# A change to a kernel

A Trainium2 kernel in raw Bass. Each change is traced through the code before it is run; then its result is given, and at the end why.

## The inputs

From the reference program:

~~~python
D_MODEL = 1024
BATCH = 1
SEQ = 128
DEPTH = 1
DEC_BATCH = 1
DEC_SEQ = 1024
PAST_LEN = 128
GRID_W = 64
GLA_HEADS = 4
GLA_KEY = D_MODEL // 2
GLA_VAL = D_MODEL
GLA_DK = GLA_KEY // GLA_HEADS
GLA_DV = GLA_VAL // GLA_HEADS
GATE_RANK = 16
GLA_TAU = 16.0
GLA_CHUNK = 64
S5_WIDTH = D_MODEL
S5_GROUP = 16
S5_GROUPS = S5_WIDTH // S5_GROUP
S5_STATE = 64
S5_CHUNK = 128
LRU_WIDTH = 3 * D_MODEL // 2
LRU_BLOCK = 128
LRU_BLOCKS = LRU_WIDTH // LRU_BLOCK
LRU_CONV = 4
LRU_C = 8.0
MLP_HIDDEN = 4 * D_MODEL
ALPHA = (2.0 * DEPTH) ** 0.25
BETA = (8.0 * DEPTH) ** -0.25
IN_WIDTHS = (GLA_KEY, GLA_KEY, GLA_VAL, GLA_VAL, 2 * GATE_RANK, S5_WIDTH, LRU_WIDTH, LRU_WIDTH, 3 * D_MODEL)
IN_COLS = sum(IN_WIDTHS)
kernel_name = "hybrid_gla_s5_rglru_flow_step"
F32 = jnp.float32
~~~

The reference program's inputs, by name, type and shape:

~~~text
x_prompt: float32 [1, 128, 1024]
x_sample: float32 [1, 1024, 1024]
state_gla: float32 [1, 1, 2, 4, 128, 256]
state_s5_re: float32 [1, 1, 2, 64, 64]
state_s5_im: float32 [1, 1, 2, 64, 64]
state_lru: float32 [1, 1, 2, 1536]
c: float32 [1, 1024]
c_ctx: float32 [1024]
w_ada: float32 [1, 1024, 6144]
b_ada: float32 [1, 6144]
w_in: float32 [1, 1024, 10272]
gla_w_gate: float32 [1, 2, 16, 512]
gla_b_gate: float32 [1, 2, 512]
gla_norm_g: float32 [1, 1024]
s5_lam_re: float32 [1, 2, 64, 64]
s5_lam_im: float32 [1, 2, 64, 64]
s5_log_step: float32 [1, 2, 64]
s5_b_re: float32 [1, 64, 64, 16]
s5_b_im: float32 [1, 64, 64, 16]
s5_c_re: float32 [1, 64, 16, 64]
s5_c_im: float32 [1, 64, 16, 64]
s5_d: float32 [1, 1024]
s5_w_glu: float32 [1, 1024, 1024]
lru_conv_w: float32 [1, 4, 1536]
lru_conv_b: float32 [1, 1536]
lru_w_a: float32 [1, 2, 12, 128, 128]
lru_b_a: float32 [1, 2, 1536]
lru_w_i: float32 [1, 2, 12, 128, 128]
lru_b_i: float32 [1, 2, 1536]
lru_lam: float32 [1, 2, 1536]
w_br_gla: float32 [1, 1024, 1024]
w_br_s5: float32 [1, 1024, 1024]
w_br_lru: float32 [1, 1536, 1024]
w_out: float32 [1, 1024, 1024]
ln1_g: float32 [1, 1024]
ln1_b: float32 [1, 1024]
ln2_g: float32 [1, 1024]
ln2_b: float32 [1, 1024]
w_mlp_in: float32 [1, 1024, 4096]
w_mlp_out: float32 [1, 4096, 1024]
~~~

## The kernel

This version passes the check below. Parts that the changes do not touch are left out, as marked.

~~~python
from contextlib import ExitStack
import numpy as np
import concourse.bass as bass
from concourse import mybir
F32 = mybir.dt.float32
F32R = mybir.dt.float32r
I32 = mybir.dt.int32
ALU = mybir.AluOpType
ACT = mybir.ActivationFunctionType
P = 128
D = 1024
KD = D // P
TC = 128
TS = 1024
T = TC + TS
NB = 3
BW = T // NB
GRID_W = 64
ROWS = TS // GRID_W
# ... lines 20 to 26 left out
GCH = 64
NPAIR = T // P
# ... lines 29 to 36 stand in the diff
XCW = LXW - CONV + 1
XCS = LXS - LXC
# ... lines 39 to 41 left out
SCH = 8
NCH = T // SCH
NCC = TC // SCH
# ... lines 45 to 48 left out
UW = 1024
# ... lines 50 to 52 left out
class Chain:
    def __init__(self, eng, sem, i=0, per=0):
        self.eng, self.sem, self.base, self.per, self.n = eng, sem, i * per, per, 0
    def mark(self, ins):
        ins.then_inc(self.sem, 1)
        self.n += 1
    def sync(self):
        self.eng.wait_ge(self.sem, self.base + self.n)
    def __call__(self, ins):
        self.mark(ins)
        self.sync()
    def end(self):
        assert self.n == self.per, (self.n, self.per)
def move(dve, out, in_):
    return dve.tensor_scalar(out, in_, 1.0, None, ALU.mult)
def grid_table(pos_r, pos_c, k):
    if k < KD // 2:
        return pos_r[:, k, :].unsqueeze(2).to_broadcast([P, ROWS, GRID_W])
    return pos_c[:, k - KD // 2, :].unsqueeze(1).to_broadcast([P, ROWS, GRID_W])
def rev(ap):
    return ap[:, ::-1]
class Core:
    def __init__(self, nc, ctx, dram):
        self.nc, self.ctx, self.dram = nc, ctx, dram
        self.zero = ctx.enter_context(nc.sbuf_tensor("zero", [P, 1], F32))[:, 0:1]
        self.psum = ctx.enter_context(nc.psum_tensor("bank", [P, 8 * 512], F32))
        self.bank = [self.psum[:, i * 512:(i + 1) * 512] for i in range(8)]
        self.stage, self.sems = 1, []
    def sem(self, name):
        self.sems.append(self.nc.alloc_semaphore(name=f"stage{self.stage}_{name}"))
        return self.sems[-1]
    def end_stage(self):
# ... lines 85 to 87 left out
class Stream:
    def __init__(self, core, ctx, name, raw_width=UW):
        nc = core.nc
        self.core = core
        self.memory = ctx.enter_context(nc.sbuf_tensor(f"{name}_raw", [P, 2 * raw_width], F32))
        self.raw = [self.memory[:, s * raw_width:s * raw_width + UW] for s in range(2)]
        self.hi = [ctx.enter_context(nc.sbuf_tensor(f"{name}_hi{s}", [P, UW], F32R)) for s in range(2)]
        self.lo = [ctx.enter_context(nc.sbuf_tensor(f"{name}_lo{s}", [P, UW], F32R)) for s in range(2)]
        self.raw_in = [core.sem(f"{name}_raw_in{s}") for s in range(2)]
        self.hi_done = core.sem(f"{name}_hi_done")
# ... lines 98 to 108 left out
    def split(self, pool, u, par, q, groups_before, width=UW, used=None):
# ... lines 110 to 118 left out
        pool.tensor_tensor(self.lo[par][:, w], self.raw[par][:, w], self.hi[par][:, w].bitcast(F32),
                           ALU.subtract).then_inc(self.split_done, 1)
    def split_hi(self, act, u, par, q, used):
# ... lines 122 to 124 left out
        act.activation(self.hi[par][:], self.raw[par], ACT.Copy).then_inc(self.hi_done, 1)
    def split_lo(self, pool, u, par):
        pool.wait_ge(self.hi_done, u + 1)
        pool.tensor_tensor(self.lo[par][:], self.raw[par], self.hi[par][:].bitcast(F32),
                           ALU.subtract).then_inc(self.split_done, 1)
    def project(self, pe, u, par, q, rhi, rlo, set_=None, nk=KD, k0=0, wait_split=True, start=True, stop=True,
# ... lines 131 to 134 left out
        for b in range(NB):
# ... lines 136 to 140 left out
            for k in range(nk):
                w = slice((k0 + k) * P, (k0 + k + 1) * P)
                for n, (wt, r) in enumerate(((self.hi, rhi), (self.hi, rlo), (self.lo, rhi))):
# ... lines 144 to 233 stand in the diff
        def sb(name, shape, dt=F32):
            return ctx.enter_context(nc.sbuf_tensor(name, shape, dt))
        def sem(name):
            return core.sem(name)
        S = Stream(core, ctx, "lru")
        lw_raw = sb("lw_raw", [P, 4 * P])
# ... lines 240 to 252 stand in the diff
        xc_hi = sb("xc_hi", [P, T], F32R)
        xc_lo = sb("xc_lo", [P, T], F32R)
        rt = [sb(f"rt{d}", [P, T]) for d in range(2)]
        it = [sb(f"it{d}", [P, T]) for d in range(2)]
        at = [sb(f"at{d}", [P, T]) for d in range(2)]
# ... lines 258 to 272 stand in the diff
                sync.sem_inc(S.split_done, 2)
                def load_x(i):
# ... lines 275 to 279 left out
                def load_gates(i):
                    if i < LBLK:
                        if i:
# ... lines 283 to 302 stand in the diff
                load_gates(1)
                load_ada(1)
# ... lines 305 to 315 left out
            @block.gpsimd
            def _(pool):
# ... lines 318 to 324 stand in the diff
                gates_lo(0)
                S.split_lo(pool, 2, 0)
                for i in range(LBLK):
                    if i + 1 < LBLK:
                        S.split_lo(pool, 2 * i + 3, 1)
                    if i + 2 < LBLK:
                        S.split_lo(pool, 2 * i + 4, 0)
                    if i + 1 < LBLK:
# ... lines 333 to 340 stand in the diff
                        w = slice(k * P, (k + 1) * P)
# ... lines 342 to 357 stand in the diff
                        pe.wait_ge(xl_done, i + 1)
                    for g in range(first, first + count):
                        n = GN * i + g
                        w = slice((g // NB) * P, (g // NB + 1) * P)
                        cols = slice(g % NB * BW, (g % NB + 1) * BW)
                        if n >= 3:
                            pe.wait_ge(g_free, n - 2)
                        out = core.bank[5 + g % 3][:, 0:BW]
# ... lines 366 to 387 stand in the diff
                            x_band(i + 1, b)
                        gates(i, 4 * b, 4)
# ... lines 390 to 396 stand in the diff
                    if u < 2 * LBLK:
                        if u >= 2:
                            act.wait_ge(x_mm if u % 2 == 0 else y_mm, NB * (u // 2))
                        S.split_hi(act, u, u % 2, u // 2, None)
                def gates_hi(i):
                    if i < LBLK:
                        act.wait_ge(lw_in, 16 * i + 16)
                        if i:
                            act.wait_ge(g_mm, GN * i)
                        act.activation(lw_hi[:], lw_raw[:], ACT.Copy).then_inc(lw_hi_done, 1)
                def evac_x(i, b):
                    if b == 0 and i:
                        act.wait_ge(conv_done, i)
                    act.wait_ge(x_mm, NB * i + b + 1)
                    src = core.bank[(NB * i + b) % 2]
                    if b == 0:
                        act.activation(lx[:, LXC:LXC + TC], src[:, 0:TC], ACT.Copy)
                        ins = act.activation(lx[:, LXS:LXS + BW - TC], src[:, TC:BW], ACT.Copy)
                    else:
                        c0 = LXS + b * BW - TC
                        ins = act.activation(lx[:, c0:c0 + BW], src[:, 0:BW], ACT.Copy)
                    ins.then_inc(x_free, 1)
# ... lines 419 to 431 left out
                def sigmoids(i, first, count):
                    for g in range(first, first + count):
# ... lines 434 to 439 left out
                        act.wait_ge(g_mm, GN * i + g + 1)
                        act.activation(dst[:, b * BW:(b + 1) * BW], core.bank[5 + g % 3][:, 0:BW], ACT.Sigmoid,
                                       bias=params[:, i, col:col + 1]).then_inc(g_free, 1)
                def decays(i):
                    act.wait_ge(g_free, GN * (i + 1))
                    if i:
                        act.wait_ge(y_done, i)
                    for d in range(2):
                        act.activation(at[d][:], rt[d][:], ACT.Exp, scale=params[:, i, PC_NEG + d:PC_NEG + d + 1])
                        act.activation(ht[d][:], rt[d][:], ACT.Exp,
                                       scale=params[:, i, PC_NEG2 + d:PC_NEG2 + d + 1]).then_inc(act_s, 1)
                    for d in range(2):
                        act.wait_ge(act_s, 2 * i + d + 1)
                        act.activation(rt[d][:], rt[d][:], ACT.Tanh,
                                       scale=params[:, i, PC_C + d:PC_C + d + 1]).then_inc(tanh_done, 1)
                def roots(i):
# ... lines 456 to 470 stand in the diff
                high_part(0)
                evac_y(0)
                for i in range(LBLK):
# ... lines 474 to 479 left out
                    unit_hi(2 * i + 4)
                    gates_hi(i + 1)
                    if i == 0:
                        act.wait_ge(c_done, 1)
                    decays(i)
                    if i + 1 < LBLK:
                        high_part(i + 1)
# ... lines 487 to 495 stand in the diff
                st = Chain(dve, dve_s)
                def coefficients():
                    dve.wait_ge(z_done, 2)
                    lam = params[:, :, PC_C:PC_C + 2]
                    st(dve.tensor_scalar(s1[:], z[:], 2.0, None, ALU.add))
# ... lines 501 to 513 left out
                    dve.sem_inc(c_done, 1)
                def convolve(i):
                    x = xc[i % 2]
                    dve.wait_ge(x_free, NB * (i + 1))
                    st(dve.tensor_scalar(x[:], lx[:, 0:XCW], params[:, i, PC_W:PC_W + 1], params[:, i, PC_B:PC_B + 1],
                                         ALU.mult, ALU.add))
                    for n in (1, 2, 3):
                        ins = dve.scalar_tensor_tensor(x[:], lx[:, n:n + XCW], params[:, i, PC_W + n:PC_W + n + 1], x[:],
# ... lines 522 to 535 left out
                def squares(i):
                    for d in range(2):
                        dve.wait_ge(tanh_done, 2 * i + d + 1)
                        dve.scalar_tensor_tensor(ht[d][:], ht[d][:], 1.0, rt[d][:], ALU.add, ALU.mult).then_inc(s_done, 1)
                def scans(i):
                    for d in range(2):
# ... lines 542 to 551 left out
                        dve.sem_inc(dir_done, 1)
                def combine(i):
                    for d, at_t in ((0, TC - 1), (1, 0)):
                        st.mark(dve.tensor_copy(fin[:, d, i:i + 1], ht[d][:, at_t:at_t + 1]))
                    if i:
                        dve.wait_ge(y_out, 16 * i)
# ... lines 558 to 563 stand in the diff
                coefficients()
                for i in range(LBLK):
# ... lines 566 to 570 left out
                    if i + 1 < LBLK:
# ... lines 572 to 581 stand in the diff
def gla(core, hhi, hlo):
    nc, dram = core.nc, core.dram
    with ExitStack() as ctx:
        ctx.callback(core.end_stage)
        def sb(name, shape, dt=F32):
            return ctx.enter_context(nc.sbuf_tensor(name, shape, dt))
        def sem(name):
            return core.sem(name)
# ... lines 590 to 672 left out
            def _(pool):
                pool.memset(ones[:], 1.0 / DV).then_inc(const_done, 1)
                pool.memset(eps[:], 1e-5).then_inc(const_done, 1)
                for d in range(2):
                    for s in range(2):
                        pool.memset(probs[d][s][:], 0.0).then_inc(const_done, 1)
                S.split(pool, 0, 0, 0, -3)
                with pool.Fori(0, HEADS) as h:
                    for j in range(UPH):
                        u, par, q_ = unit(h, j)
                        S.split(pool, u, par, q_, 3 * u - 3)
# ... lines 684 to 905 left out
LAGS = SCH + 1
KW = SCH * S5I
def s5_and_gates(core, hhi, hlo):
    nc, dram = core.nc, core.dram
    with ExitStack() as ctx:
        ctx.callback(core.end_stage)
        def sb(name, shape, dt=F32):
            return ctx.enter_context(nc.sbuf_tensor(name, shape, dt))
        def sem(name):
            return core.sem(name)
# ... lines 916 to 936 left out
            def tmp_sb(name, shape):
                return early.enter_context(nc.sbuf_tensor(name, shape, F32))
# ... lines 939 to 1158 left out
                def band(n):
                    u, b = divmod(n, NB)
                    par = u % 2
                    if b == 0:
                        pe.wait_ge(S.split_done, u + 3)
                    if n >= 2:
                        pe.wait_ge(band_free, n - 1)
                    out = core.bank[n % 2][:, 0:BW]
                    cols = slice(b * BW, (b + 1) * BW)
                    for k in range(KD):
                        w = slice(k * P, (k + 1) * P)
                        for x, (wts, r) in enumerate(((S.hi, hhi), (S.hi, hlo), (S.lo, hhi))):
                            mm = pe.matmul(out, wts[par][:, w], r[:, k, cols],
                                           start=(k == 0 and x == 0), stop=(k == KD - 1 and x == 2))
                    mm.then_inc(band_done, 1)
# ... lines 1174 to 1583 left out
    nc, dram = core.nc, core.dram
    with ExitStack() as ctx:
        ctx.callback(core.end_stage)
        def sb(name, shape, dt=F32):
            return ctx.enter_context(nc.sbuf_tensor(name, shape, dt))
        def sem(name):
            return core.sem(name)
# ... lines 1591 to 1601 left out
        pos_r = sb("mrg_pos_r", [P, KD // 2, ROWS])
        pos_c = sb("mrg_pos_c", [P, KD // 2, GRID_W])
        pos_in, pos_done = sem("pos_in"), sem("pos_done")
        gt = [sb(f"gt{s}", [P, T]) for s in range(2)]
        (used, filled, hi_f, glu_done, mix_done, dve_s, merged_done) = (
            sem(n) for n in ("used", "filled", "hi_f", "glu_done", "mix_done", "dve_s", "merged_done"))
# ... lines 1608 to 1847 left out
def layer_norm(core, x, xsum, gain, bias, name, store=None):
    nc, dram = core.nc, core.dram
    with ExitStack() as ctx:
        ctx.callback(core.end_stage)
        def sb(n, shape, dt=F32):
            return ctx.enter_context(nc.sbuf_tensor(f"{name}_{n}", shape, dt))
        def sem(n):
            return core.sem(f"{name}_{n}")
        ones = sb("ones", [P, P])
        eps = sb("eps", [P, 1])
        g, be = sb("g", [P, KD]), sb("b", [P, KD])
# ... lines 1859 to 1861 left out
        const_done, g_in, mean_mm, cent_done, sq_done, qs_done, var_mm, sd_done, norm_done, dve_s, out_done, y_out = (
            sem(n) for n in ("const_done", "g_in", "mean_mm", "cent_done", "sq_done", "qs_done", "var_mm", "sd_done", "norm_done", "dve_s",
                             "out_done", "y_out"))
        with nc.Block() as block:
            @block.gpsimd
            def _(pool):
                pool.memset(ones[:], 1.0 / D).then_inc(const_done, 1)
                pool.memset(eps[:], LN_EPS).then_inc(const_done, 1)
            @block.sync
            def _(sync):
                sync.dma_start(g[:], dram[gain]).then_inc(g_in, 16)
                sync.dma_start(be[:], dram[bias]).then_inc(g_in, 16)
                if store is not None:
                    for b in range(NB):
                        sync.wait_ge(out_done, KD * (b + 1))
                        cols = slice(b * BW, (b + 1) * BW)
                        sync.dma_start(dram[store].rearrange("k p t -> p k t")[:, :, cols], x[:, :, cols]).then_inc(y_out, 16)
                    sync.wait_ge(y_out, 16 * NB)
            @block.tensor
            def _(pe):
                pe.wait_ge(const_done, 2)
                for b in range(NB):
                    pe.matmul(core.bank[b][:, 0:BW], ones[:], xsum[:, b * BW:(b + 1) * BW],
                              start=True, stop=True).then_inc(mean_mm, 1)
                for b in range(NB):
                    pe.wait_ge(qs_done, b + 1)
                    pe.matmul(core.bank[3 + b][:, 0:BW], ones[:], qs[b][:], start=True, stop=True).then_inc(var_mm, 1)
            @block.scalar
            def _(act):
                act.wait_ge(const_done, 2)
                for b in range(NB):
                    act.wait_ge(cent_done, b + 1)
                    act.activation(sq[b][:], x[:, :, b * BW:(b + 1) * BW], ACT.Square).then_inc(sq_done, 1)
                act.wait_ge(g_in, 32)
                for b in range(NB):
                    act.wait_ge(var_mm, b + 1)
                    act.activation(sd[b][:], core.bank[3 + b][:, 0:BW], ACT.Sqrt, bias=eps[:, 0:1]).then_inc(sd_done, 1)
                for b in range(NB):
                    act.wait_ge(norm_done, b + 1)
                    for k in range(KD):
                        xk = x[:, k, b * BW:(b + 1) * BW]
                        act.activation(xk, xk, ACT.Identity, scale=g[:, k:k + 1], bias=be[:, k:k + 1]).then_inc(out_done, 1)
# ... lines 1904 to 1920 left out
def mlp(core, mod, x1, xsum):
    nc, dram = core.nc, core.dram
    with ExitStack() as ctx:
        ctx.callback(core.end_stage)
        def sb(name, shape, dt=F32):
            return ctx.enter_context(nc.sbuf_tensor(name, shape, dt))
        def sem(name):
            return core.sem(name)
# ... lines 1929 to 1931 left out
        hhi = sb("h2hi", [P, KD, T], F32R)
        hlo = sb("h2lo", [P, KD, T], F32R)
# ... lines 1934 to 1937 left out
        (h_done, hi_done, lo_done, scaled, ahi_done, alo_done, alo_free, dve_s) = (
            sem(n) for n in ("h_done", "hi_done", "lo_done", "scaled", "ahi_done", "alo_done", "alo_free", "mlp_dve"))
# ... lines 1940 to 1943 left out
        with nc.Block() as block:
            @block.sync
            def _(sync):
                S.prime(sync)
                sync.sem_inc(alo_free, 2 * NB)
                sync.sem_inc(out_free[0], NB)
                sync.sem_inc(out_free[1], NB)
                with sync.Fori(0, NHG) as i:
                    for j in range(UG):
                        u = UG * i + j
                        S.load(sync, u, j % 2, dram["mlp_units"][bass.ds(u, 1)].rearrange("a p n -> (a p) n"))
            @block.gpsimd
            def _(pool):
                with pool.Fori(0, NHG) as i:
                    for j in range(UG):
                        before = cum(j - 2) if j >= 2 else (cum(UG + j - 2) - GPG)
                        S.split(pool, UG * i + j, j % 2, UG // 2 * i + j // 2, GPG * i + before)
            @block.tensor
            def _(pe):
                with pe.Fori(0, NHG) as i:
# ... lines 1964 to 1979 left out
                    for j in range(HG, UG):
                        pe.wait_ge(S.split_done, UG * i + j + 3)
                        for e in range(2):
# ... lines 1983 to 1987 left out
                            for k in range(HG):
# ... lines 1989 to 1991 left out
                                for b in range(NB):
                                    out = core.bank[3 * e + b][:, 0:BW]
                                    cols = slice(b * BW, (b + 1) * BW)
                                    for n, (wt, r) in enumerate(((S.hi, ahi), (S.hi, alo), (S.lo, ahi))):
                                        mm = pe.matmul(out, wt[j % 2][:, w], r[:, k, cols], start=(k == 0 and n == 0),
# ... lines 1997 to 2000 left out
            def _(act):
                for k in range(KD):
                    act.wait_ge(h_done, k + 1)
                    act.activation(hhi[:, k, :], rl[k % 2][:], ACT.Copy).then_inc(hi_done, 1)
                act.wait_ge(lo_done, KD)
                with act.Fori(0, NHG) as i:
                    for j in range(HG):
                        for b in range(NB):
                            cols = slice(b * BW, (b + 1) * BW)
                            act.wait_ge(S.proj_done, GPG * i + NB * j + b + 1 + PROJ0)
                            act.wait_ge(alo_free, NB * HG * i + NB * j + b + 1)
                            act.activation(rl[j % 2][:, cols], core.bank[3 * (j % 2) + b][:, 0:BW], ACT.Relu).then_inc(S.bank_free[j % 2], 1)
                            act.wait_ge(S.bank_free[j % 2], 3 + NB * (HG // 2 * i + j // 2) + b + 1)
                            act.activation(ahi[:, j, cols], rl[j % 2][:, cols], ACT.Square).then_inc(ahi_done, 1)
            @block.vector
            def _(dve):
                for k in range(KD + 1):
                    if k < KD:
                        if k >= 2:
                            dve.wait_ge(lo_done, k - 1)
                        for c, cols in ((0, slice(0, TC)), (1, slice(TC, T))):
                            ins = dve.tensor_scalar(rl[k % 2][:, cols], x1[:, k, cols], mod[:, 4 * KD + k, c:c + 1],
# ... lines 2023 to 2032 left out
                with dve.Fori(0, NHG) as i:
                    st = Chain(dve, dve_s, i, PER)
                    su = Chain(dve, sum_s, i, KD)
                    for j in range(HG):
                        for b in range(NB):
# ... lines 2038 to 2043 left out
                            dve.sem_inc(alo_free, 1)
                    st.end()
                    for m in range(KD):
                        par = m % 2
                        for b in range(NB):
                            bk = core.bank[3 * par + b]
                            dve.wait_ge(S.proj_done, GPG * i + NB * HG + NB * m + b + 1 + PROJ0)
                            c0 = b * BW
                            if b == 0:
                                dve.scalar_tensor_tensor(x1[:, m, 0:TC], bk[:, 0:TC], mod[:, 5 * KD + m, 0:1], x1[:, m, 0:TC],
                                                         ALU.mult, ALU.add)
                                c0 = TC
                            dve.scalar_tensor_tensor(x1[:, m, c0:(b + 1) * BW], bk[:, c0 - b * BW:BW],
                                                     mod[:, 5 * KD + m, 1:2], x1[:, m, c0:(b + 1) * BW],
                                                     ALU.mult, ALU.add).then_inc(out_free[par], 1)
                        dve.wait_ge(out_free[par], NB * KD // 2 * i + NB * (m // 2) + 2 * NB)
                        if m == 0:
                            su(move(dve, xsum[:], x1[:, 0, :]))
                        else:
                            su(dve.tensor_tensor(xsum[:], xsum[:], x1[:, m, :], ALU.add))
                    su.end()
def build(nc, dram):
# ... lines 2066 to 2077 stand in the diff
        xsum = ctx.enter_context(nc.sbuf_tensor("xsum", [P, T], F32))
        merge(core, mod, x1, xsum)
        layer_norm(core, x1, xsum, "ln1_g", "ln1_b", "ln1")
        mlp(core, mod, x1, xsum)
        layer_norm(core, x1, xsum, "ln2_g", "ln2_b", "ln2", store="y")
def units(w, tiles):
    k, m = w.shape
    return np.ascontiguousarray(w.reshape(k // P, P, m // P, P).transpose(2, 1, 0, 3)).reshape(m // P, P, k)[tiles]
def tables():
# ... lines 2087 to 2096 left out
    return {"pos_r": table(ROWS), "pos_c": table(GRID_W), "keep": keep, "ident": np.eye(P, dtype=np.float32)}
def layout(a):
    f = {n: np.asarray(v) for n, v in a.items()}
    cols = np.cumsum((0, 512, 512, 1024, 1024, 32, 1024, 1536, 1536, 3072))
    w_in = f["w_in"][0]
    part = [w_in[:, cols[n]:cols[n + 1]] for n in range(9)]
    q, k, v, r, glr, u, lx, ly, gates = part
# ... lines 2104 to 2110 stand in the diff
    out["lru_units"] = np.stack([ulx, uly], axis=1).reshape(2 * LBLK, P, UW)
    wa, wi = f["lru_w_a"][0], f["lru_w_i"][0]
    out["lru_w"] = np.ascontiguousarray(np.stack([wa[0], wi[0], wa[1], wi[1]], axis=1).transpose(0, 2, 1, 3)).reshape(LBLK, P, 4 * P)
    def rows(m):
        return m.reshape(-1, LBLK, P)
    prm = np.concatenate([rows(f["lru_conv_w"][0]), rows(f["lru_conv_b"][0]), rows(f["lru_b_a"][0]),
# ... lines 2117 to 2139 left out
    st = np.stack([f["state_s5_re"][0, 0], f["state_s5_im"][0, 0]])
# ... lines 2141 to 2165 left out
    arrays, dram = {}, {}
    for name, a in layout(inputs).items():
        arrays[f"in_{name}"] = a
        dram[name] = nc.dram_tensor(f"in_{name}", a.shape, mybir.dt.from_np(a.dtype), kind="ExternalInput").ap()
    for name, shape in SCRATCH.items():
        dram[name] = nc.dram_tensor(f"mid_{name}", shape, F32, kind="Internal").ap()
    for name, shape in OUTPUTS.items():
        dram[name] = nc.dram_tensor(f"out_{name}", shape, F32, kind="ExternalOutput").ap()
# ... lines 2174 to 2180 left out
~~~

## The check

Each version is built for the chip and then run in the instruction-level simulator with its race detector on. The run must end, and the outputs must be finite and agree with the reference within bounds. A version can fail by a data race, a semaphore race, a deadlock, NaN or inf, wrong values, a read of memory that it has not written, or a refusal by the build. The simulator fills memory that was never written with NaN and refuses most reads of bytes that still belong to an earlier tile.

## Change 1, to the kernel above

~~~diff
--- before.py
+++ after.py
@@ -29,8 +29,8 @@
 LBLK = 12
 CONV = 4
 LRU_C = 8.0
-NMOD1 = 3 * KD
-NMOD2 = NMOD1 + KD
+NMOD1 = 2 * KD
+NROW = KD - 1
 LXW = T + 6
 LXC = 2
 LXS = TC + 5
@@ -144,90 +144,7 @@
                     mm = pe.matmul(out, wt[par][:, w], r[:, k, cols],
                                    start=(start and k == 0 and n == 0), stop=(stop and k == nk - 1 and n == 2))
             mm.then_inc(self.proj_done, 1)
-def modulate(core, hhi, hlo, mod, csilu):
-    nc, dram = core.nc, core.dram
-    with ExitStack() as ctx:
-        ctx.callback(core.end_stage)
-        def sb(name, shape, dt=F32):
-            return ctx.enter_context(nc.sbuf_tensor(name, shape, dt))
-        def sem(name):
-            return core.sem(name)
-        NSLOT = 8
-        NADA = NMOD1
-        ada = [sb(f"ada{s}", [P, UW]) for s in range(NSLOT)]
-        x = sb("x", [P, KD, T])
-        h = [sb(f"h{s}", [P, T]) for s in range(2)]
-        cvec = sb("cvec", [P, KD, 2])
-        bada = sb("bada", [P, 6 * KD])
-        pos_r = sb("pos_r", [P, KD // 2, ROWS])
-        pos_c = sb("pos_c", [P, KD // 2, GRID_W])
-        small_in, x_in, silu_done, mod_mm, pos_done = (
-            sem(n) for n in ("small_in", "x_in", "silu_done", "mod_mm", "pos_done"))
-        ada_in = [sem(f"ada_in{s}") for s in range(NSLOT)]
-        dve_step, h_done, hi_done, lo_done = (
-            sem(n) for n in ("dve_step", "h_done", "hi_done", "lo_done"))
-        with nc.Block() as block:
-            @block.sync
-            def _(sync):
-                sync.dma_start(cvec[:], dram["cvec"]).then_inc(small_in, 16)
-                sync.dma_start(bada[:], dram["bada"]).then_inc(small_in, 16)
-                sync.dma_start(pos_r[:], dram["pos_r"]).then_inc(small_in, 16)
-                sync.dma_start(pos_c[:], dram["pos_c"]).then_inc(small_in, 16)
-                for m in range(NADA):
-                    if m == NSLOT:
-                        sync.dma_start(x[:], dram["x_t"].rearrange("k p t -> p k t")).then_inc(x_in, 16)
-                    if m >= NSLOT:
-                        sync.wait_ge(mod_mm, m - NSLOT + 1)
-                    sync.dma_start(ada[m % NSLOT][:], dram["w_ada"][m]).then_inc(ada_in[m % NSLOT], 16)
-            @block.gpsimd
-            def _(pool):
-                pool.memset(core.zero, 0.0)
-            @block.tensor
-            def _(pe):
-                pe.wait_ge(silu_done, 1)
-                for m in range(NADA):
-                    pe.wait_ge(ada_in[m % NSLOT], 16 * (m // NSLOT + 1))
-                    for k in range(KD):
-                        mm = pe.matmul(core.bank[m // (2 * KD)][:, 2 * m:2 * m + 2], ada[m % NSLOT][:, k * P:(k + 1) * P],
-                                       csilu[:, k, :], start=(k == 0), stop=(k == KD - 1))
-                    mm.then_inc(mod_mm, 1)
-            @block.scalar
-            def _(act):
-                act.wait_ge(small_in, 64)
-                act.activation(csilu[:], cvec[:], ACT.Silu).then_inc(silu_done, 1)
-                for k in range(KD):
-                    act.wait_ge(h_done, k + 1)
-                    act.activation(hhi[:, k, :], h[k % 2][:], ACT.Copy).then_inc(hi_done, 1)
-            @block.vector
-            def _(dve):
-                step = Chain(dve, dve_step)
-                dve.wait_ge(small_in, 64)
-                dve.wait_ge(x_in, 16)
-                for k in range(KD):
-                    xs = x[:, k, TC:].rearrange("p (r c) -> p r c", c=GRID_W)
-                    dve.tensor_tensor(xs, xs, grid_table(pos_r, pos_c, k), ALU.add).then_inc(pos_done, 1)
-                def take(bank, lo, hi):
-                    dve.wait_ge(mod_mm, hi)
-                    step(dve.tensor_tensor(
-                        mod[:, lo:hi, :], core.bank[bank][:, 2 * lo:2 * hi].rearrange("p (m c) -> p m c", c=2),
-                        bada[:, lo:hi].unsqueeze(2).to_broadcast([P, hi - lo, 2]), ALU.add))
-                take(0, 0, 2 * KD)
-                step(dve.tensor_scalar(mod[:, KD:2 * KD, :], mod[:, KD:2 * KD, :], 1.0, None, ALU.add))
-                dve.wait_ge(pos_done, KD)
-                for k in range(KD + 1):
-                    if k < KD:
-                        if k >= 2:
-                            dve.wait_ge(lo_done, k - 1)
-                        for c, cols in ((0, slice(0, TC)), (1, slice(TC, T))):
-                            ins = dve.tensor_scalar(h[k % 2][:, cols], x[:, k, cols], mod[:, KD + k, c:c + 1],
-                                                    mod[:, k, c:c + 1], ALU.mult, ALU.add)
-                        ins.then_inc(h_done, 1)
-                    if k:
-                        dve.wait_ge(hi_done, k)
-                        dve.tensor_tensor(hlo[:, k - 1, :], h[(k - 1) % 2][:], hhi[:, k - 1, :].bitcast(F32),
-                                          ALU.subtract).then_inc(lo_done, 1)
-                take(1, 2 * KD, NADA)
-def lru(core, hhi, hlo, mod, csilu):
+def modulate_and_lru(core, hhi, hlo, mod):
     nc, dram = core.nc, core.dram
     with ExitStack() as ctx:
         ctx.callback(core.end_stage)
@@ -240,13 +157,26 @@
         lw_hi = sb("lw_hi", [P, 4 * P], F32R)
         lw_lo = sb("lw_lo", [P, 4 * P], F32R)
         params = sb("lru_params", [P, LBLK, NPC])
-        ada = [sb(f"lru_ada{s}", [P, UW]) for s in range(2)]
-        bada = sb("lru_bada", [P, 6 * KD])
+        ada = [sb(f"ada{s}", [P, UW]) for s in range(NB)]
+        bada = sb("bada", [P, 6 * KD])
+        csilu = sb("csilu", [P, KD, 2])
         z = sb("lru_z", [P, LBLK, 2])
         s1 = sb("lru_s1", [P, LBLK, 2])
         s2 = sb("lru_s2", [P, LBLK, 2])
         acc = sb("lru_acc", [P, LBLK, 2])
         tiny = sb("lru_tiny", [P, 1])
+        with ExitStack() as early:
+            def tmp_sb(name, shape):
+                return early.enter_context(nc.sbuf_tensor(name, shape, F32))
+            x = tmp_sb("x", [P, KD, T])
+            pos_r = tmp_sb("pos_r", [P, KD // 2, ROWS])
+            pos_c = tmp_sb("pos_c", [P, KD // 2, GRID_W])
+            crow = tmp_sb("crow", [P, 2, D])
+            prod = tmp_sb("prod", [P, D])
+            dot = tmp_sb("dot", [P, NROW, 2])
+            wrow = [tmp_sb(f"wrow{s}", [P, D]) for s in range(5)]
+            wcol = [tmp_sb(f"wcol{s}", [P, UW]) for s in range(4)]
+            h = [tmp_sb(f"h{s}", [P, BW]) for s in range(4)]
         lx = sb("lx", [P, LXW])
         ly = [sb(f"ly{s}", [P, T]) for s in range(2)]
         xc = [sb(f"xc{s}", [P, XCW]) for s in range(2)]
@@ -258,15 +188,23 @@
         ht = [sb(f"ht{d}", [P, T]) for d in range(2)]
         y = sb("lru_y", [P, T])
         fin = sb("lru_fin", [P, 2, LBLK])
-        (params_in, bada_in, lw_in, lw_hi_done, lw_done, zero_done, z_done, c_done, dve_s, act_s, x_mm, x_free, y_mm,
+        (params_in, lw_in, lw_hi_done, lw_done, zero_done, z_done, c_done, dve_s, act_s, x_mm, x_free, y_mm,
          y_free, g_mm, g_free, ada_used, conv_done, xh_done, xl_done, tanh_done, s_done, f_done, b_done, dir_done, y_done,
          y_out, fin_out, mod_done) = (
             sem(n) for n in (
-                "params_in", "bada_in", "lw_in", "lw_hi_done", "lw_done", "zero_done", "z_done", "c_done", "dve_s", "act_s",
+                "params_in", "lw_in", "lw_hi_done", "lw_done", "zero_done", "z_done", "c_done", "dve_s", "act_s",
                 "x_mm", "x_free", "y_mm", "y_free", "g_mm", "g_free", "ada_used", "conv_done", "xh_done", "xl_done",
                 "tanh_done", "s_done", "f_done", "b_done", "dir_done", "y_done", "y_out", "fin_out", "mod_done"))
-        ada_in = [sem(f"lru_ada_in{s}") for s in range(2)]
+        ada_in = [sem(f"ada_in{s}") for s in range(NB)]
+        small_in, crow_in, silu_done, row_used, col_used, pos_done, h_done, hi_done, lo_done = (
+            sem(n) for n in ("small_in", "crow_in", "silu_done", "row_used", "col_used", "pos_done", "h_done", "hi_done",
+                             "lo_done"))
+        wrow_in = [sem(f"wrow_in{s}") for s in range(5)]
+        wcol_in = [sem(f"wcol_in{s}") for s in range(4)]
+        x_in = [sem(f"x_in{k}") for k in range(KD)]
         GN = 4 * NB
+        NCOL = NMOD1 - NROW
+        NLATE = 6 * KD - NMOD1
         with nc.Block() as block:
             @block.sync
             def _(sync):
@@ -283,20 +221,48 @@
                             sync.wait_ge(lw_done, i)
                         sync.dma_start(lw_raw[:], dram["lru_w"][i]).then_inc(lw_in, 16)
                 def load_ada(i):
-                    if i < LBLK:
+                    for a in range(NB * i, min(NB * i + NB, NLATE)):
                         if i:
-                            sync.wait_ge(ada_used, 2 * i)
-                        for a in range(2):
-                            sync.dma_start(ada[a][:], dram["w_ada"][NMOD1 + 2 * i + a]).then_inc(ada_in[a], 16)
+                            sync.wait_ge(ada_used, a - NB + 1)
+                        sync.dma_start(ada[a % NB][:], dram["w_ada"][NCOL + a]).then_inc(ada_in[a % NB], 16)
+                def load_row(m):
+                    if m >= 5:
+                        sync.wait_ge(row_used, 2 * (m - 4))
+                    sync.dma_start(wrow[m % 5][:], dram["w_ada_rows"][m]).then_inc(wrow_in[m % 5], 16)
+                def load_col(m):
+                    if m >= 4:
+                        sync.wait_ge(col_used, m - 3)
+                    sync.dma_start(wcol[m % 4][:], dram["w_ada"][m]).then_inc(wcol_in[m % 4], 16)
+                def load_pixels(k):
+                    sync.dma_start(x[:, k, :], dram["x_t"][k]).then_inc(x_in[k], 16)
                 def store_y(i):
                     sync.wait_ge(y_done, i + 1)
                     sync.dma_start(dram["y_lru"][i + 1], y[:]).then_inc(y_out, 16)
+                sync.dma_start(csilu[:], dram["cvec"]).then_inc(small_in, 16)
+                sync.dma_start(crow[:].rearrange("p c d -> p (c d)"),
+                               dram["crow"].rearrange("c d -> (c d)").partition_broadcast(P)).then_inc(crow_in, 16)
+                for m in range(4):
+                    load_col(m)
+                    load_row(m)
+                load_row(4)
+                sync.dma_start(bada[:], dram["bada"]).then_inc(small_in, 16)
+                sync.dma_start(pos_r[:], dram["pos_r"]).then_inc(small_in, 16)
+                sync.dma_start(pos_c[:], dram["pos_c"]).then_inc(small_in, 16)
+                for k in range(4):
+                    load_pixels(k)
+                load_row(5)
+                load_col(4)
+                load_row(6)
+                load_col(5)
+                for k in range(4, KD):
+                    load_pixels(k)
+                for m in range(6, NCOL):
+                    load_col(m)
                 load_x(0)
                 load_y(0)
                 sync.dma_start(params[:, :, 0:PC_NEG], dram["lru_params"]).then_inc(params_in, 16)
                 load_gates(0)
                 load_ada(0)
-                sync.dma_start(bada[:], dram["bada"]).then_inc(bada_in, 16)
                 load_x(1)
                 load_y(1)
                 load_x(2)
@@ -318,7 +284,7 @@
                 def gates_lo(i):
                     pool.wait_ge(lw_hi_done, i + 1)
                     pool.tensor_tensor(lw_lo[:], lw_raw[:], lw_hi[:].bitcast(F32), ALU.subtract).then_inc(lw_done, 1)
-                pool.memset(lx[:], 0.0).then_inc(zero_done, 1)
+                pool.memset(core.zero, 0.0).then_inc(zero_done, 1)
                 pool.memset(tiny[:], 1e-30).then_inc(zero_done, 1)
                 S.split_lo(pool, 0, 0)
                 S.split_lo(pool, 1, 1)
@@ -333,8 +299,14 @@
                         gates_lo(i + 1)
             @block.tensor
             def _(pe):
-                def band(u, b, out):
+                def late(a):
+                    pe.wait_ge(ada_in[a % NB], 16 * (a // NB + 1))
+                    c0 = BW + 2 * a
+                    return [(core.bank[7][:, c0:c0 + 2], ada[a % NB][:, k * P:(k + 1) * P], csilu[:, k, :]) for k in range(KD)]
+                def band(u, b, out, a=NLATE):
                     cols = slice(b * BW, (b + 1) * BW)
+                    if a < NLATE:
+                        part = late(a)
                     if b == 0:
                         pe.wait_ge(S.split_done, u + 3)
                     for k in range(KD):
@@ -342,16 +314,24 @@
                         for n, (wts, r) in enumerate(((S.hi, hhi), (S.hi, hlo), (S.lo, hhi))):
                             mm = pe.matmul(out, wts[u % 2][:, w], r[:, k, cols],
                                            start=(k == 0 and n == 0), stop=(k == KD - 1 and n == 2))
+                        if a < NLATE:
+                            ins = pe.matmul(part[k][0], part[k][1], part[k][2], start=(k == 0), stop=(k == KD - 1))
+                    if a < NLATE:
+                        ins.then_inc(ada_used, 1)
                     return mm
                 def x_band(i, b):
                     n = NB * i + b
+                    if i == 0:
+                        pe.wait_ge(lo_done, KD * (b + 1))
                     if n >= 2:
                         pe.wait_ge(x_free, n - 1)
                     band(2 * i, b, core.bank[n % 2][:, 0:BW]).then_inc(x_mm, 1)
                 def y_band(i, b):
                     if i:
                         pe.wait_ge(y_free, NB * (i - 1) + b + 1)
-                    band(2 * i + 1, b, core.bank[2 + b][:, 0:BW]).then_inc(y_mm, 1)
+                    if i and b == 0:
+                        pe.wait_ge(g_free, GN * i)
+                    band(2 * i + 1, b, core.bank[2 + b][:, 0:BW], NB * (i - 1) + b if i else NLATE).then_inc(y_mm, 1)
                 def gates(i, first, count):
                     if first == 0:
                         pe.wait_ge(lw_done, i + 1)
@@ -366,22 +346,16 @@
                         pe.matmul(out, lw_hi[:, w], xc_hi[:, cols], start=True, stop=False)
                         pe.matmul(out, lw_hi[:, w], xc_lo[:, cols], start=False, stop=False)
                         pe.matmul(out, lw_lo[:, w], xc_hi[:, cols], start=False, stop=True).then_inc(g_mm, 1)
-                def modulation(i):
-                    if i:
-                        pe.wait_ge(g_free, GN * i)
-                    for a in range(2):
-                        pe.wait_ge(ada_in[a], 16 * i + 16)
-                        c0 = BW + 2 * (2 * i + a)
-                        for k in range(KD):
-                            mm = pe.matmul(core.bank[7][:, c0:c0 + 2], ada[a][:, k * P:(k + 1) * P], csilu[:, k, :],
-                                           start=(k == 0), stop=(k == KD - 1))
-                        mm.then_inc(ada_used, 1)
-                pe.wait_ge(zero_done, 2)
+                pe.wait_ge(silu_done, 1)
+                for m in range(NCOL):
+                    pe.wait_ge(wcol_in[m % 4], 16 * (m // 4 + 1))
+                    for k in range(KD):
+                        mm = pe.matmul(core.bank[7][:, 2 * m:2 * m + 2], wcol[m % 4][:, k * P:(k + 1) * P],
+                                       csilu[:, k, :], start=(k == 0), stop=(k == KD - 1))
+                    mm.then_inc(col_used, 1)
                 for b in range(NB):
                     x_band(0, b)
-                for b in range(NB):
                     y_band(0, b)
-                modulation(0)
                 for i in range(LBLK):
                     for b in range(NB):
                         if i + 1 < LBLK:
@@ -390,7 +364,6 @@
                     if i + 1 < LBLK:
                         for b in range(NB):
                             y_band(i + 1, b)
-                        modulation(i + 1)
             @block.scalar
             def _(act):
                 def unit_hi(u):
@@ -456,15 +429,25 @@
                     for d in range(2):
                         act.wait_ge(s_done, 2 * i + d + 1)
                         act.activation(rt[d][:], ht[d][:], ACT.Sqrt, bias=tiny[:, 0:1]).then_inc(f_done, 1)
+                act.wait_ge(small_in, 16)
+                act.activation(csilu[:], csilu[:], ACT.Silu).then_inc(silu_done, 1)
+                act.wait_ge(crow_in, 16)
+                act.activation(crow[:], crow[:], ACT.Silu).then_inc(silu_done, 1)
+                for n in range(NB * KD):
+                    b, k = divmod(n, KD)
+                    act.wait_ge(h_done, n + 1)
+                    act.activation(hhi[:, k, b * BW:(b + 1) * BW], h[n % 4][:], ACT.Copy).then_inc(hi_done, 1)
+                    if n == 1:
+                        unit_hi(0)
+                    if n == 3:
+                        unit_hi(1)
                 act.wait_ge(params_in, 16)
                 lam = params[:, :, PC_C:PC_C + 2]
-                unit_hi(0)
-                unit_hi(1)
                 gates_hi(0)
                 act.activation(z[:], lam, ACT.Abs).then_inc(z_done, 1)
                 act.wait_ge(z_done, 1)
                 act.activation(z[:], z[:], ACT.Exp, scale=-1.0).then_inc(z_done, 1)
-                act.wait_ge(zero_done, 2)
+                act.wait_ge(zero_done, 3)
                 for b in range(NB):
                     evac_x(0, b)
                 unit_hi(2)
@@ -487,9 +470,9 @@
                     roots(i)
                     if i + 1 < LBLK:
                         evac_y(i + 1)
-                act.wait_ge(ada_used, 2 * LBLK)
+                act.wait_ge(ada_used, NLATE)
                 act.activation(mod[:, NMOD1:6 * KD, :],
-                               core.bank[7][:, BW:BW + 2 * (6 * KD - NMOD1)].rearrange("p (m c) -> p m c", c=2),
+                               core.bank[7][:, BW:BW + 2 * NLATE].rearrange("p (m c) -> p m c", c=2),
                                ACT.Copy).then_inc(mod_done, 1)
             @block.vector
             def _(dve):
@@ -558,6 +541,48 @@
                     dve.wait_ge(y_free, NB * (i + 1))
                     st(dve.tensor_tensor(y[:], ht[0][:], ht[1][:], ALU.add))
                     dve.tensor_tensor(y[:], y[:], ly[i % 2][:], ALU.mult).then_inc(y_done, 1)
+                def modulation():
+                    dve.wait_ge(silu_done, 2)
+                    for m in range(NROW):
+                        dve.wait_ge(wrow_in[m % 5], 16 * (m // 5 + 1))
+                        for c in range(2):
+                            ins = dve.scalar_tensor_tensor(prod[:], wrow[m % 5][:], 1.0, crow[:, c, :], ALU.mult, ALU.mult,
+                                                           accum_out=dot[:, m, c:c + 1])
+                            ins.then_inc(row_used, 1)
+                            dve.wait_ge(row_used, 2 * m + c + 1)
+                    dve.wait_ge(small_in, 64)
+                    for k in range(KD):
+                        dve.wait_ge(x_in[k], 16)
+                        xs = x[:, k, TC:].rearrange("p (r c) -> p r c", c=GRID_W)
+                        dve.tensor_tensor(xs, xs, grid_table(pos_r, pos_c, k), ALU.add).then_inc(pos_done, 1)
+                    bias = bada[:, 0:NMOD1].unsqueeze(2).to_broadcast([P, NMOD1, 2])
+                    dve.wait_ge(col_used, NCOL)
+                    st.mark(dve.tensor_tensor(mod[:, 0:NROW, :], dot[:], bias[:, 0:NROW], ALU.add))
+                    st(dve.tensor_tensor(mod[:, NROW:NMOD1, :], core.bank[7][:, 0:2 * NCOL].rearrange("p (m c) -> p m c", c=2),
+                                         bias[:, NROW:NMOD1], ALU.add))
+                    st(dve.tensor_scalar(mod[:, KD:2 * KD, :], mod[:, KD:2 * KD, :], 1.0, None, ALU.add))
+                    dve.wait_ge(pos_done, KD)
+                    for n in range(NB * KD + 1):
+                        if n < NB * KD:
+                            b, k = divmod(n, KD)
+                            if n >= 4:
+                                dve.wait_ge(lo_done, n - 3)
+                            lo, hi = b * BW, (b + 1) * BW
+                            parts = [(0, lo, TC), (1, TC, hi)] if b == 0 else [(1, lo, hi)]
+                            for c, x0, x1 in parts:
+                                ins = dve.tensor_scalar(h[n % 4][:, x0 - lo:x1 - lo], x[:, k, x0:x1], mod[:, KD + k, c:c + 1],
+                                                        mod[:, k, c:c + 1], ALU.mult, ALU.add)
+                            ins.then_inc(h_done, 1)
+                        if n:
+                            b, k = divmod(n - 1, KD)
+                            cols = slice(b * BW, (b + 1) * BW)
+                            dve.wait_ge(hi_done, n)
+                            dve.tensor_tensor(hlo[:, k, cols], h[(n - 1) % 4][:], hhi[:, k, cols].bitcast(F32),
+                                              ALU.subtract).then_inc(lo_done, 1)
+                modulation()
+                dve.wait_ge(lo_done, NB * KD)
+                st(dve.memset(lx[:], 0.0))
+                dve.sem_inc(zero_done, 1)
                 dve.wait_ge(params_in, 16)
                 convolve(0)
                 low_part(0)
@@ -572,10 +597,9 @@
                         low_part(i + 1)
                     scans(i)
                     combine(i)
-                dve.wait_ge(bada_in, 16)
                 dve.wait_ge(mod_done, 1)
-                late = mod[:, NMOD1:6 * KD, :]
-                dve.tensor_tensor(late, late, bada[:, NMOD1:6 * KD].unsqueeze(2).to_broadcast([P, 6 * KD - NMOD1, 2]),
+                rest = mod[:, NMOD1:6 * KD, :]
+                dve.tensor_tensor(rest, rest, bada[:, NMOD1:6 * KD].unsqueeze(2).to_broadcast([P, NLATE, 2]),
                                   ALU.add).then_inc(mod_done, 1)
                 dve.wait_ge(mod_done, 2)
                 dve.tensor_scalar(mod[:, 4 * KD:5 * KD, :], mod[:, 4 * KD:5 * KD, :], 1.0, None, ALU.add)
@@ -2066,12 +2090,10 @@
     with ExitStack() as ctx:
         core = Core(nc, ctx, dram)
         mod = ctx.enter_context(nc.sbuf_tensor("mod", [P, 6 * KD, 2], F32))
-        csilu = ctx.enter_context(nc.sbuf_tensor("csilu", [P, KD, 2], F32))
         with ExitStack() as hctx:
             hhi = hctx.enter_context(nc.sbuf_tensor("hhi", [P, KD, T], F32R))
             hlo = hctx.enter_context(nc.sbuf_tensor("hlo", [P, KD, T], F32R))
-            modulate(core, hhi, hlo, mod, csilu)
-            lru(core, hhi, hlo, mod, csilu)
+            modulate_and_lru(core, hhi, hlo, mod)
             gla(core, hhi, hlo)
             s5_and_gates(core, hhi, hlo)
         x1 = ctx.enter_context(nc.sbuf_tensor("x1", [P, KD, T], F32))
@@ -2104,7 +2126,9 @@
     out = tables()
     out["cvec"] = np.ascontiguousarray(np.stack([f["c_ctx"], f["c"][0]], axis=1).reshape(KD, P, 2).transpose(1, 0, 2))
     out["bada"] = np.ascontiguousarray(f["b_ada"][0].reshape(6 * KD, P).T)
-    out["w_ada"] = units(f["w_ada"][0], slice(None))
+    out["w_ada"] = units(f["w_ada"][0], slice(NROW, None))
+    out["w_ada_rows"] = np.ascontiguousarray(f["w_ada"][0][:, 0:NROW * P].T).reshape(NROW, P, D)
+    out["crow"] = np.ascontiguousarray(np.stack([f["c_ctx"], f["c"][0]]))
     x = np.concatenate([f["x_prompt"][0], f["x_sample"][0]], axis=0)
     out["x_t"] = np.ascontiguousarray(x.T).reshape(KD, P, T)
     ulx, uly, ug = units(lx, slice(None)), units(ly, slice(None)), units(gates, slice(None))
~~~

### Trace

1. Hunks in order.
- Constants: NMOD1 becomes 16, NMOD2 goes, NROW = 7.
- `modulate` is removed and `modulate_and_lru` replaces both functions.
- Buffers: three `ada` slots, local `csilu`, and an `early` stack (x, pos_r, pos_c, crow, prod, dot, five wrow, four wcol, four h) closed before `lx` is allocated.
- Semaphores: `small_in`, `crow_in`, per-slot `wrow_in`, `wcol_in`, `x_in[k]`; NCOL = 9, NLATE = 32.
- Sync: new load order; `load_ada` moves three tiles per block.
- Pool: clears `core.zero` instead of `lx`.
- PE: column products go to bank 7 columns 0:18, and late products are interleaved in `y_band` at columns 384 up.
- ACT: two Silu operations, then a loop of 24 hi parts.
- DVE: `modulation()` and the `lx` memset.
- Tail, `build` and `layout`: `w_ada` starts at tile 7; `w_ada_rows` and `crow` are new.

2. Space, per partition in bytes. hhi and hlo take 73728, mod 384, Stream 24576, lw_* 6144, ada 12288, bada 192, csilu 64, the z group 384, zero and tiny 8. Early: 36864 + 256 + 1024 + 8192 + 4096 + 56 + 20480 + 16384 + 6144 = 93496. The later tensors from `lx` to `fin` come to about 73.9 thousand, so early sets the peak. The sum is 211264 plus `params`. NPC is left out; at about 15 columns that is 720, giving 211984 against about 208 KiB. It fits by less than 1 KiB, subject to that unseen number and any padding.

3. Reused bytes. Do the later tensors overwrite early data still in use? DVE runs `dve.wait_ge(lo_done, NB * KD)`, then the `lx` memset, then `sem_inc(zero_done, 1)`. By then all 24 h parts are converted (hi_done is waited before each lo), the rows were consumed in DVE order, and `col_used` 9 was waited. ACT writes `ly` and `lx` only after `act.wait_ge(zero_done, 3)`, a total needing both Pool memsets and the DVE step. DVE's own later writes follow. Closed.

4. Modulation indices. `w_ada[m]` is now tile 7+m, so columns 0..8 give tiles 7..15, and late a gives w_ada[9+a], tile 16+a = NMOD1+a. Rows: w_ada_rows[m][p] is weight column 128m+p, dotted with crow[:, c, :], which suits mod[:, m, c]. The 1.0 is added to tiles 8..15 after both pieces are written and waited by `st`. The values are right.

5. Bank 7. PE writes 0:18, and DVE reads them after col_used 9 while PE is on banks 0 to 4. The first gates on bank 7 wait for xl_done, which DVE raises after `modulation()`. Late writes: `y_band(i, 0)` waits g_free 12i, so every Sigmoid read of the earlier gates is over. For i = 1 late is 0..2, for i = 6 it is 15..17, for i = 11 it is 30, 31 and then 32, which is skipped. Each group starts at k = 0 with `start`; the PSUM page of the Trainium skill says this clears bits over the bank, not data, and the band interleaved with it lies in banks 2..4. Earlier late columns keep their data. ACT's final read waits ada_used 32 and follows the last Sigmoids. No conflict.

6. `load_ada`. a = 3 waits ada_used 1, which is y_band(1,0); a = 5 waits 3, y_band(1,2). This blocks Sync at `load_ada(1)` later than before. Is anything needed by y_band(1) issued behind it? Units 2 and 3 (`load_x(1)`, `load_y(1)`), unit 4, gate weights 0 and 1 all stand in front. No cycle there. In the loop, load_ada(j) waits for y_band(j), which needs load_y(j); that loop's lines are left out, so the order of the two cannot be checked.

7. Start-up. load_row(5) waits row_used 2, load_col(4) waits col_used 1, load_col(8) waits 5; DVE and PE reach those counts without anything behind in the Sync queue, given the first loads. ACT halts at n = 1 in `unit_hi(0)` until load_x(0) lands; Sync reaches load_x(0) independently of h. x_band(0,0) waits lo_done 8 and split_done 3; x_band(0,2) waits lo_done 24 and x_free 1, and ACT's evac_x(0,0) waits for zero_done 3, which comes after lo_done 24. It runs.

8. Input semaphores. Writes: `sync.dma_start(csilu[:], dram["cvec"]).then_inc(small_in, 16)`, and later bada, pos_r and pos_c on the same `small_in`. ACT: `act.wait_ge(small_in, 16)`, then Silu on csilu. Can something other than csilu's own DMA supply the 16? Between csilu and bada stand the crow load, load_col(0..3) and load_row(0..4); the tests `if m >= 4` and `if m >= 5` are false for all of them, so Sync never waits. bada is thus issued with csilu possibly unfinished, and pos_r and pos_c follow, also unwaited.

9. Does queue order save it? The DMA page of the Trainium skill says completion is not FIFO per issuing engine, that each engine's increment lands separately, and that two in-flight DMAs sharing one semaphore can fill each other's count. With csilu at 15 and one increment of bada, the count is 16 and ACT reads csilu while its last share is missing. Nothing orders bada behind the Silu: Sync has no wait on silu_done. The DVE wait for 64 is the total and sound, but ACT's 16 is a partial count out of 64. So one wait can be met by different increments.

10. Other semaphores for contrast. crow_in and params_in have one DMA each, x_in[k] one each; wcol_in slot reuse follows `col_used`, wrow_in follows `row_used`, and ada_in follows `ada_used`. These are clean. h slots: n = 4 waits lo_done 1, n = 23 waits 20, n%4 matching. Clean.

11. New operands. The `scalar_tensor_tensor` with accum_out has SBUF inputs starting at partition 0; the crow load is a partition broadcast on the source side, allowed. PE reads hhi and hlo by band after lo_done. csilu is written in place by ACT, and PE waits silu_done 1, which csilu's Silu raises first in ACT order.

12. Weighing. The shared small_in with a wait at 16 is present on every schedule as an unsafe wait, at the very start of ACT's program. The unseen loop order, the close space sum and the consequent read of csilu rank behind it. The forecast is a semaphore race at `act.wait_ge(small_in, 16)`; the remaining doubt is whether the detector treats same-queue DMAs as ordered.

Verdict before the run: it fails with a semaphore race (chance of passing: 20 in 100).

### Result

The version failed with a semaphore race.

~~~text
SemaphoreRace: SP (I-64) increments semaphore 138:stage1_small_in from 16 to 32 and is not ordered after Activation (I-3130)'s wait for it >= 16, which can be met by SP (I-53) (incremented it to 16) and also by this update: on hardware the wait may pass after either.
~~~

## Trying a fix

Steps 8 and 9 found it: I-53 is the `csilu` load, I-64 the likely `bada` load, and I-3130 ACT's wait for `small_in` at 16. The repair must give the `csilu` load its own count; making Sync wait would serialize loads. DVE's total becomes 48.

~~~diff
--- before.py
+++ after.py
@@ -200,4 +200,5 @@
             sem(n) for n in ("small_in", "crow_in", "silu_done", "row_used", "col_used", "pos_done", "h_done", "hi_done",
                              "lo_done"))
+        cvec_in = sem("cvec_in")
         wrow_in = [sem(f"wrow_in{s}") for s in range(5)]
         wcol_in = [sem(f"wcol_in{s}") for s in range(4)]
@@ -239,5 +240,5 @@
                     sync.wait_ge(y_done, i + 1)
                     sync.dma_start(dram["y_lru"][i + 1], y[:]).then_inc(y_out, 16)
-                sync.dma_start(csilu[:], dram["cvec"]).then_inc(small_in, 16)
+                sync.dma_start(csilu[:], dram["cvec"]).then_inc(cvec_in, 16)
                 sync.dma_start(crow[:].rearrange("p c d -> p (c d)"),
                                dram["crow"].rearrange("c d -> (c d)").partition_broadcast(P)).then_inc(crow_in, 16)
@@ -430,5 +431,5 @@
                         act.wait_ge(s_done, 2 * i + d + 1)
                         act.activation(rt[d][:], ht[d][:], ACT.Sqrt, bias=tiny[:, 0:1]).then_inc(f_done, 1)
-                act.wait_ge(small_in, 16)
+                act.wait_ge(cvec_in, 16)
                 act.activation(csilu[:], csilu[:], ACT.Silu).then_inc(silu_done, 1)
                 act.wait_ge(crow_in, 16)
@@ -551,5 +552,5 @@
                             ins.then_inc(row_used, 1)
                             dve.wait_ge(row_used, 2 * m + c + 1)
-                    dve.wait_ge(small_in, 64)
+                    dve.wait_ge(small_in, 48)
                     for k in range(KD):
                         dve.wait_ge(x_in[k], 16)
~~~

`cvec_in` has one DMA and one wait for its full 16, so no other load can meet it. `small_in` keeps three loads and one wait for all 48. The patch adds one semaphore and no SBUF bytes. What remains is what the race may have hidden: the left-out Sync loop around `load_ada`, which now waits for `y_band(i)`, and the reuse of the early bytes. Steps 3 and 10 hold, so a pass is likely. Chance of passing: 85 in 100.

The patched version passed the check.

The run confirms the repair in the simulator; the patched version was not run on a chip. The patch cures the fault and gives up neither an overlap nor a part of the change. The try's "must" is too strong: ACT could instead wait for `small_in` at 64, but Silu would then also wait for the `bada` and position loads. The forecast's "now waits for `y_band(i)`" is false for blocks 0 and 11: `load_ada(0)` does not wait, and `load_ada(11)` loads nothing.

## Why change 1 failed

The message rests on this rule, which holds for DMA increments: an increment that a wait did not count must be ordered after that wait, or after the increments that the wait counted. Here the second load's increment is ordered after neither. The old kernel also used `small_in` for four loads, but ACT there waited for the full 64.

A chip can be harmed (not run): by the DMA page's rule on two DMAs in flight on one semaphore, Silu could read part of csilu before it lands.

The trace in hindsight. The forecast was right. Step 8 found the wait with four contributors and showed Sync never pausing before bada; step 9 supplied the DMA rule, and the message confirms the unsafe wait.

A false detail, in step 1: "moves three tiles per block". With NLATE = 32, `min(NB * i + NB, NLATE)` leaves two tiles for block 10 and none for block 11. It did not affect the verdict. Step 5's "while PE is on banks 0 to 4" is also inexact: after the column products PE is held at `pe.wait_ge(lo_done, KD * (b + 1))`, and DVE raises `lo_done` only after that read; its conclusion stands.

Step 2 rested on the unprinted NPC, and step 6 left open the loop order in the left-out Sync lines. The patched version keeps those buffers and that order, so its pass settles space and deadlock for the simulator. Step 12's doubt whether same-queue DMAs count as ordered is settled for the increments that this wait can meet: the checker objected to two SP increments.

To carry over. When merged code makes one consumer wait for part of a semaphore that several DMAs increment, check that every increment the wait does not count is ordered after that wait or after the increments that it counts; issuing the DMAs in order on one queue does not give that order. Otherwise wait for the full total, or give the load a semaphore of its own.
